# A change to a kernel

A Trainium2 kernel in Tile. Each change is traced through the code before it is run; then its result is given, and at the end why.

## The inputs

From the reference program:

~~~python
D_MODEL = 1024
BATCH = 1
SEQ = 1024
DEPTH = 1
CHUNK = 64
LEFT_CHUNKS = 8
BAND = (LEFT_CHUNKS + 1) * CHUNK
ATT_HEADS = 8
ATT_HEAD_DIM = 64
ATT_WIDTH = ATT_HEADS * ATT_HEAD_DIM
MAX_REL_DIST = 128
SGU_CHUNK = 128
SGU_GROUPS = 4
SGU_WIDTH = 512
SGU_GROUP_DIM = SGU_WIDTH // SGU_GROUPS
N_BRANCHES = 2
IN_WIDTH = 3 * ATT_WIDTH + 2 * SGU_WIDTH + N_BRANCHES * D_MODEL
D_FF = -(-(8 * D_MODEL) // (3 * 256)) * 256
EPS = 1e-6
_first_inputs = first_inputs
_narrow_inputs = first_inputs
D_PLE = 256
M_HEADS = 4
M_HEAD_DIM = 128
M_WIDTH = M_HEADS * M_HEAD_DIM
M_CONV = 5
M_CHUNK = 64
N_GATE = 4 * M_HEADS
A_HEADS = 8
A_KV_HEADS = 2
A_HEAD_DIM = 64
A_WIDTH = A_HEADS * A_HEAD_DIM
A_KV_WIDTH = A_KV_HEADS * A_HEAD_DIM
A_GROUP = A_HEADS // A_KV_HEADS
WINDOW = 128
A_BLOCK = 128
MIX_WIDTH = M_WIDTH + A_WIDTH
IN_WIDTH_2 = 4 * M_WIDTH + N_GATE + A_WIDTH + 2 * A_KV_WIDTH
D_FF_2 = ((-(-8 * D_MODEL // 3) + 255) // 256) * 256
ALPHA = (2 * DEPTH) ** 0.25
KW = 16
def setup_inputs(seed=0):
    out = dict(first_inputs(seed))
    for name, value in second_inputs(seed + 1).items():
        if name != "x":
            out[name + "_2"] = value
    for name, value in third_inputs(seed + 2).items():
        if name != "x":
            out[name + "_3"] = value
    return out
def setup_inputs(seed=0):
    import zlib
    import numpy as np
    out = dict(_drawn_inputs(seed))
    spreads = {}
    factors = {'conv_b_2': 35.832}
    for name, (base, spread) in spreads.items():
        noise = np.random.default_rng([zlib.crc32(name.encode()), seed]).standard_normal(out[name].shape)
        drawn = base * np.exp(spread * noise) if base else spread * noise
        out[name] = __import__('jax').numpy.asarray(drawn.astype(out[name].dtype))
    for name, factor in factors.items():
        out[name] = (out[name] * factor).astype(out[name].dtype)
    return out
~~~

## The kernel

This version passes the check below. Parts that the changes do not touch are left out, as marked.

~~~python
import math
from contextlib import ExitStack
import numpy as np
import concourse.bass as bass
import concourse.tile as tile
from concourse import mybir
from concourse._compat import with_exitstack
F32 = mybir.dt.float32
F32R = mybir.dt.float32r
AF = mybir.ActivationFunctionType
ALU = mybir.AluOpType
AX = mybir.AxisListType
PSUM = bass.MemoryType.PSUM
DRAM = bass.MemoryType.DRAM
P = 128
S = 1024
D = 1024
NT = S // P
KD = D // P
HS = S // 2
F_TILES = 2816 // P
LAST = 4
BIG = 1e30
EPS = 1e-6
@with_exitstack
def kernel_body(ctx: ExitStack, tc: tile.TileContext, a, out, blocks=(1, 2, 3)):
    nc = tc.nc
    mm = nc.tensor.matmul
# ... lines 29 to 32 left out
    def pool(name, bufs=1, space=None, side=None, c=ctx):
        kw = {} if space is None else {"space": space}
        if side:
            kw["side"] = side
        if space is not DRAM:
            kw["reuse_waits"] = "tile"
        return c.enter_context(tc.tile_pool(name=name, bufs=bufs, **kw))
    def f(ap):
        return ap.bitcast(F32)
    def row_bcast(src, n, off=0):
        return bass.AP(tensor=src.tensor, offset=src.offset + off, ap=[[0, P], [1, n]])
# ... lines 44 to 47 left out
    sq_c = const.tile([P, 4, P], F32, name="sq_c")
    nc.scalar.dma_start(sq_c, a["squares"])
    ident = sq_c[:, 0]
    mhalf = const.tile([P, 1], F32, name="mhalf")
    nc.vector.memset(mhalf, -0.5)
    eps_c = const.tile([P, 1], F32, name="eps_c")
    nc.vector.memset(eps_c, EPS)
    cols = const.tile([P, a["cols"].shape[1]], F32, name="cols")
    nc.scalar.dma_start(cols, a["cols"])
    COL = a["col_at"]
    half = const.tile([P, COL["halved"]], F32, name="half")
    nc.vector.tensor_scalar(out=half, in0=cols[:, 0:COL["halved"]], scalar1=0.5, scalar2=None, op0=ALU.mult)
    def col(name, i, src=None):
        o = COL[name] + i
        return (cols if src is None else src)[:, o:o + 1]
    def weight(src, pl=wp, bufs=4):
        raw = wp.tile([P, 1024], F32, name="w_raw", tag="w_raw", bufs=2)
        nc.sync.dma_start(raw, src)
        hi = pl.tile([P, 1024], F32R, name="w_hi", tag="w_hi", bufs=bufs)
        lo = pl.tile([P, 1024], F32R, name="w_lo", tag="w_lo", bufs=bufs)
        nc.vector.tensor_copy(hi, raw)
        nc.gpsimd.tensor_tensor(out=lo, in0=raw, in1=f(hi), op=ALU.subtract)
        return hi, lo
    def mm3(out_, terms, start=True, stop=True):
        n = len(terms)
        for i, ((lh, ll), (rh, rl)) in enumerate(terms):
            mm(out_, lh, rh, start=start and i == 0, stop=False)
            mm(out_, lh, rl, start=False, stop=False)
            mm(out_, ll, rh, start=False, stop=stop and i == n - 1)
    lane, turn = ["any"], [0]
    def mmtile(tag=None, bufs=2, shape=(P, 512)):
        if tag is None:
            tag = lane[0]
            if tag == "any":
                turn[0] += 1
                tag = ("mm", "mf", "mm")[turn[0] % 3]
            bufs = {"mm": 2, "mf": 1, "co": 3}[tag]
            if tag == "co":
                return pl_s[0].tile(list(shape), F32, name=tag, tag=tag, bufs=bufs)
        return ps.tile(list(shape), F32, name=tag, tag=tag, bufs=bufs)
    class on:
        def __init__(self, name):
            self.name = name
        def __enter__(self):
            self.old, lane[0] = lane[0], self.name
        def __exit__(self, *_):
            lane[0] = self.old
    def kslice(w, k, n=P):
        return tuple(t[:, k * n:(k + 1) * n] for t in w)
    def xslice(x, k, c0, c1):
        return tuple(t[:, k, c0:c1] for t in x)
    def fm(w, xh, nk=KD, k0=0, pt=None, start=True, stop=True):
        pt = mmtile() if pt is None else pt
        mm3(pt, [(kslice(w, k0 + k), xslice(xh, k, 0, HS)) for k in range(nk)], start, stop)
        return pt
    def split(hi, lo, src, scale=1.0, bias=None, eng=nc.vector):
        if bias is None:
            act(out=hi, in_=src, func=AF.Copy, scale=scale)
            if scale == 1.0:
                eng.tensor_tensor(out=lo, in0=src, in1=f(hi), op=ALU.subtract)
            else:
                stt(out=lo, in0=src, scalar=scale, in1=f(hi), op0=ALU.mult, op1=ALU.subtract)
        else:
            act(out=hi, in_=src, func=AF.Identity, bias=bias)
            stt(out=lo, in0=src, scalar=bias, in1=f(hi), op0=ALU.add, op1=ALU.subtract)
    def rstd_of(pl, ssum, n, eps, tag="rstd"):
        r = pl.tile([P, 1], F32, name=tag, tag=tag, bufs=4)
        ts(out=r, in0=ssum, scalar1=1.0 / n, scalar2=eps, op0=ALU.mult, op1=ALU.add)
        nc.gpsimd.tensor_tensor(out=r, in0=r, in1=mhalf, op=ALU.pow)
        return r
    def to_fm(xn, x_fm, t, nk=KD):
        hi, lo = x_fm[t // 4]
        c0 = (t % 4) * P
        for g in range(0, nk, 4):
            pt = mmtile("tr", 2)
            for j in range(4):
                nc.tensor.transpose(pt[:, j * P:(j + 1) * P], xn[:, (g + j) * P:(g + j + 1) * P], ident)
            pv = pt.rearrange("p (a b) -> p a b", a=4)
            split(hi[:, g:g + 4, c0:c0 + P], lo[:, g:g + 4, c0:c0 + P], pv)
    def rms_rows(pl, xt, gain, dst, tag="junk"):
        junk = pl.tile([P, D], F32, name="junk", tag=tag, bufs=1)
        ssum = pl.tile([P, 1], F32, name="ssum", tag="ssum", bufs=4)
        act(out=junk, in_=xt, func=AF.Square, accum_out=ssum)
        r = rstd_of(pl, ssum, D, EPS)
        stt(out=dst, in0=xt, scalar=r, in1=gain, op0=ALU.mult, op1=ALU.mult)
    class Staged:
        def __init__(self, *stages):
            self.stages, self.at, self.items = stages, 0, []
        def __call__(self, *item):
            if item:
                self.items.append(item)
            for k in range(len(self.stages) - 1, -1, -1):
                if 0 <= self.at - k < len(self.items):
                    self.stages[k](*self.items[self.at - k])
            self.at += 1
        def flush(self):
            for _ in self.stages[1:]:
                self()
    class FM:
        def __init__(self, parts):
            self.at = [(p_, j) for p_ in parts for j in range(p_.shape[1])]
        def __getitem__(self, idx):
            p_, k, c = idx
            if isinstance(k, slice):
                part, j = self.at[k.start]
                return part[p_, j:j + k.stop - k.start, c]
            part, j = self.at[k]
            return part[p_, j, c]
    def four(t):
        return t.rearrange("p (k c) -> p k c", c=HS)
    def fm_half(unit, tag):
        return tuple(FM([four(unit(f"{tag}{j}{g}")) for g in range(2)]) for j in range(2))
    def units(pl, n, tag="unit"):
        def unit(name):
            return pl.tile([P, 2048], F32R, name=name, tag=tag, bufs=n)
        return unit
    def same(dst, src, hf):
        return dst[:, hf * HS:(hf + 1) * HS], src
    def to_grid(dst, src, hf):
        d = dst.rearrange("p (c r) -> p c r", r=16)[:, :, 8 * hf:8 * hf + 8]
        return d, src.rearrange("p (r c) -> p c r", r=8)
    def same_rev(dst, src, hf):
        return dst[:, (1 - hf) * HS:(2 - hf) * HS], src[:, ::-1]
    def to_grid_rev(dst, src, hf):
        d, s = to_grid(dst, src, 1 - hf)
        return d, s[:, ::-1, ::-1]
    def heads_q(dst, src, hf, bias=None, view=same, eng=nc.vector):
        for h in range(2):
            o = 64 * h
            hi, sv = view(dst[o:o + 64, h], src[o:o + 64], hf)
            lo, _ = view(dst[64 - o:128 - o, h], src[o:o + 64], hf)
            split(hi, lo, sv, bias=None if bias is None else bias[o:o + 64], eng=eng)
    def heads_k(dst, dlo, src, hf, bias=None, view=same, dup=False):
# ... lines 181 to 199 left out
    def heads_v(dst, vt, nb=NT):
        for g in range(0, nb, 4):
            pt = mmtile("tr", 2)
            for j in range(4):
                nc.tensor.transpose(pt[:, j * P:(j + 1) * P], vt[:, (g + j) * P:(g + j + 1) * P], ident)
            pv = pt.rearrange("p (b h d) -> p h b d", b=4, h=2)
            split(dst[:, :, g:g + 4, 0:64], dst[:, :, g:g + 4, 64:128], pv)
    def attend(*args, **kw):
        for _ in attend_steps(*args, **kw):
            pass
    def attend_steps(pl, qs, qh, ks, kl, vs, bias_of, blocks_of, dst_of, smax=640, sink=None,
               act_norm=False, deep=False, rev=False):
        extra = 1 if sink is not None else 0
        for u in range(NT // 2):
# ... lines 214 to 216 left out
            if not act_norm:
                pth, ptl = (pl.tile([P, nb, 2 * P], F32R, name=n, tag=n, bufs=1) for n in ("pth", "ptl"))
            else:
                pth, ptl = (wp.tile([P, nb, 2 * P], F32R, name=n, tag=n, bufs=4) for n in ("w_hi", "w_lo"))
            for z in range(2):
# ... lines 222 to 226 left out
                sp = pl_s[0].tile([P, np_, 512], F32, name="sp", tag="sp", bufs=(3 if deep else 2) if smax < 512 else 1)
# ... lines 228 to 234 left out
                st = pl.tile([P, smax + extra], F32, name="st", tag="st", bufs=3 if act_norm else 2)
                nmax = pl.tile([P, 1], F32, name="nmax", tag="nmax", bufs=4)
# ... lines 237 to 243 left out
                ssum = pl.tile([P, 1], F32, name="ssum", tag="ssum", bufs=4)
# ... lines 245 to 253 left out
                    pt = mmtile("tr", 2)
# ... lines 255 to 259 left out
            pv = mmtile("mm", 2)[:, :2 * P] if deep else pl_s[0].tile([P, 2 * P], F32, name="pv", tag="pv", bufs=1)
# ... lines 261 to 269 left out
            part = pl.tile([64, 2 * P], F32, name="part", tag="part", bufs=1)
# ... lines 271 to 278 left out
    def ffn(pl, x_fm, acc, w_in, w_out, before_last, done, group=2):
        pend = None
        def up(fi):
            at = tuple(pl.tile([P, S], F32R, name=f"act_{j}", tag=f"act_{j}", bufs=4) for j in ("hi", "lo"))
            wg, wu = weight(w_in[fi]), weight(w_in[F_TILES + fi])
            for hf in range(2):
                g = fm(wg, x_fm[hf])
                u = fm(wu, x_fm[hf])
                sg = pl.tile([P, HS], F32, name="sg", tag="sg", bufs=1)
# ... lines 288 to 292 left out
            return at
        def down(fis, ats, done=None):
            ws = [weight(w_out[fi]) for fi in fis]
            for t in range(NT):
                for n in range(2):
                    pt = mmtile()
                    mm3(pt, [(tuple(x[:, t * P:(t + 1) * P] for x in at), kslice(w, n, 512))
                             for at, w in zip(ats, ws)])
                    h = acc[t][:, n * 512:(n + 1) * 512]
                    tt(out=h, in0=h, in1=pt, op=ALU.add)
                if done:
                    done(t)
# ... lines 305 to 316 left out
    def tm(x_fm, t, ws, c0=0, n=512, nk=2, width=512, pt=None, start=True, stop=True, k0=0):
        pt = mmtile() if pt is None else pt
        hi, lo = x_fm[t // 4]
        r = slice((t % 4) * P, (t % 4 + 1) * P)
        terms = []
        for j, w in enumerate(ws):
            for k in range(nk):
                kk = k0 + j * nk + k
                terms.append(((hi[:, kk, r], lo[:, kk, r]),
                              tuple(x[:, k * width + c0:k * width + c0 + n] for x in w)))
        mm3(pt[:, :n], terms, start, stop)
        return pt
    def block1(x_src, begin, finish):
# ... lines 330 to 332 left out
        def new_fm(tag):
            return [fm_half(unit, f"{tag}{hf}") for hf in range(2)]
# ... lines 335 to 337 left out
        attT = rp.tile([P, 4, S], F32, name="attT")
        with ExitStack() as c:
            np1 = pool("norm1", c=c)
            gain = np1.tile([P, D], F32, name="gain")
            for t in range(NT):
                xt = np1.tile([P, D], F32, name="xt", tag="xt", bufs=4)
# ... lines 344 to 346 left out
                xn = np1.tile([P, D], F32, name="xn", tag="xn", bufs=2)
                rms_rows(np1, xt, gain, xn)
                to_fm(xn, x_fm, t)
        gates_d = dram.tile([16, P, S], F32, name="gates_d")
        with ExitStack() as c:
# ... lines 352 to 354 left out
            for hp in range(4):
# ... lines 356 to 359 left out
                kl = ap_.tile([P, S], F32R, name="kl", tag="kl", bufs=2)
                vt = ap_.tile([P, S], F32, name="vt", tag="vt", bufs=1)
# ... lines 362 to 368 left out
                for h in range(2):
                    hd = 2 * hp + h
                    bias = ap_.tile([P, 640], F32, name="bias", tag="bias", bufs=2)
# ... lines 372 to 376 left out
                    def dst_of(u, src, hp=hp, h=h):
                        return attT[64 * h:64 * h + 64, hp, u * 256:(u + 1) * 256], src
# ... lines 379 to 381 left out
                for ci in ((0, 1, 2), (3, 4, 5, 6), (7, 8, 9, 10), (11, 12, 13, 14, 15))[hp]:
                    wg = weight(a["w_in"][16 + ci])
                    for hf in range(2):
                        with on("mf"):
                            pt = fm(wg, x_fm[hf])
                        go = ap_.tile([P, HS], F32, name="go", tag="go", bufs=2)
# ... lines 388 to 391 left out
        with ExitStack() as c:
            sp_ = pool("sgu", c=c)
            bs_b = sp_.tile([P, 512], F32, name="bs_b")
            nc.scalar.dma_start(bs_b, row_bcast(a["sgu_b"], 512))
            lg = sp_.tile([P, 512], F32, name="lg")
            nc.scalar.dma_start(lg, row_bcast(a["sgu_norm_gain"], 512))
            lb = sp_.tile([P, 512], F32, name="lb")
            nc.scalar.dma_start(lb, row_bcast(a["sgu_norm_bias"], 512))
            wsT = sp_.tile([P, 4, P], F32, name="wsT")
# ... lines 401 to 404 left out
            vln = sp_.tile([P, NT, 512], F32, name="vln")
            uT = sp_.tile([P, 4, S], F32, name="uT")
# ... lines 407 to 416 left out
            for g in range(4):
                for hf in range(2):
# ... lines 419 to 422 left out
                    mx = sp_.tile([P, 4, P], F32, name="mx", tag="mx", bufs=2)
# ... lines 424 to 429 left out
        with ExitStack() as c:
            bp = pool("br", c=c)
            att_u = [tuple(bp.tile([P, 4, HS], F32R, name=f"att{hf}{j}") for j in range(2)) for hf in range(2)]
# ... lines 433 to 437 left out
            for ci in range(8):
                w = weight(a["w_br"][ci])
                for hf in range(2):
                    gs = []
                    for b in range(2):
                        g = bp.tile([P, HS], F32, name="gt", tag="gt", bufs=4)
# ... lines 444 to 454 left out
        h = [hp_.tile([P, D], F32, name=f"h{t}") for t in range(NT)]
        h_fm = new_fm("h1")
        with ExitStack() as c:
            np1 = pool("norm2", c=c)
            gain = np1.tile([P, D], F32, name="gain")
# ... lines 460 to 463 left out
            def norm(t):
                xns[t] = np1.tile([P, D], F32, name="xn", tag="xn", bufs=2)
                rms_rows(np1, h[t], gain, xns[t])
# ... lines 467 to 477 left out
        def before_last():
            mo.close()
            nxt.append(begin())
            np1 = pool("norm3", c=mp)
            gain = np1.tile([P, D], F32, name="gain")
            nc.scalar.dma_start(gain, row_bcast(a["norm_final"], D))
            nxt.append((np1, gain))
        done = Staged(lambda t: rms_rows(*(nxt[1][0], h[t], nxt[1][1], h[t])),
                      *(lambda t, fn=fn: fn(t, h[t], nxt[0], nxt[1][0]) for fn in finish))
        with ExitStack() as c:
            fp = pool("ffn1", side="right", c=c)
            ffn(fp, h_fm, h, a["w_ffn_in"], a["w_ffn_out"], before_last, done)
        mp.close()
        return nxt[0]
    def layer_norm(pl, src, dst, n, eps, g, b):
        nch = (n + 511) // 512
        st = pl.tile([P, nch, 6], F32, name="bn_st", tag="bn_st", bufs=3)
        for i in range(nch):
            nc.vector.bn_stats(out=st[:, i], in_=src[:, i * 512:(i + 1) * 512])
        mv = pl.tile([P, 2], F32, name="bn_mv", tag="bn_mv", bufs=4)
        nc.vector.bn_aggr(out=mv, in_=st)
        r = rstd_of(pl, mv[:, 1:2], 1, eps, "lrstd")
        ts(out=dst, in0=src, scalar1=mv[:, 0:1], scalar2=r, op0=ALU.subtract, op1=ALU.mult)
        if g is not None:
            tt(out=dst, in0=dst, in1=g, op=ALU.mult)
            (nc.gpsimd if n == D else nc.vector).tensor_tensor(out=dst, in0=dst, in1=b, op=ALU.add)
    ALPHA = 2.0 ** 0.25
    x2_d = dram.tile([S, D], F32, name="x2_d")
    def begin2():
        st = ExitStack()
        unit = units(pool("m2", c=st), 8)
        return st, [fm_half(unit, f"x2{hf}") for hf in range(2)]
    def finish1(t, ht, nxt, pl):
        nc.sync.dma_start(x2_d[t * P:(t + 1) * P], ht)
        to_fm(ht, nxt[1], t)
    mix_d = dram.tile([4, P, S], F32, name="mix_d")
    pj_d = [dram.tile([P, S], F32, name=f"pj_d{j}") for j in range(6)]
    pp_d = dram.tile([2, NT, P, HS], F32, name="pp_d")
    rows_d = dram.tile([2, 8, S], F32, name="rows_d")
    dec_d = dram.tile([8, 8], F32, name="dec_d")
    late = []
    def flush():
        while late:
            nc.sync.dma_start(*late.pop(0))
    def gqa(unit, unitb, h):
        with ExitStack() as c:
            gp = pool("gqa", c=c)
            pl_s[0] = pool("s2", space=PSUM, c=c)
            far = gp.tile([P, 384], F32, name="far")
            nc.scalar.dma_start(far, a["far"])
            sink = gp.tile([P, 8], F32, name="sink")
            nc.scalar.dma_start(sink, row_bcast(a["attn_sink_2"], 8))
            ts(out=sink, in0=sink, scalar1=-1.0, scalar2=None, op0=ALU.mult)
            def staged(src):
                r = wp.tile([P, S], F32, name="w_raw", tag="w_raw", bufs=2)
                nc.sync.dma_start(r, src)
                return r
            def halves(x):
                return [x[:, hf * HS:(hf + 1) * HS] for hf in range(2)]
# ... lines 537 to 542 left out
            def load_q(hp):
                qs = two(gp.tile([P, 2048], F32R, name="qs", tag="qs", bufs=1) if hp % 2 else unitb("qs"))
                for hf, v in enumerate(halves(staged(pj_d[2 + hp]))):
                    heads_q(qs, v, hf, eng=nc.gpsimd if hp else nc.vector)
                return qs
            qs = load_q(0)
            flush()
            mixa, mixb = ([tuple(four(unit(f"mix{i}{hf}{j}")) for j in range(2)) for hf in range(2)] for i in range(2))
            load_fm(mixa, mix_d, 4, nc.gpsimd)
            for t in range(NT):
                nc.sync.dma_start(h[t], x2_d[t * P:(t + 1) * P])
            for hp in range(4):
                aT = gp.tile([P, S], F32, name="aT", tag="aT", bufs=2)
                for hh in range(2):
                    hd = 2 * hp + hh
                    kv = hd // 4
                    bias = gp.tile([P, 384], F32, name="bias", tag="bias", bufs=2)
                    nc.gpsimd.tensor_scalar(out=bias, in0=far, scalar1=-(2.0 ** (2 - hd)), scalar2=None, op0=ALU.mult)
                    def bias_of(t):
                        return bias[:, (P if t == 0 else 0):(256 if t == NT - 1 else 384)]
                    def dst_of(u, src, aT=aT, hh=hh):
                        return aT[64 * hh:64 * hh + 64, u * 256:(u + 1) * 256], src
# ... lines 565 to 573 left out
                if hp < 2:
                    n = hp
                    ws = [weight(a["w_out_2"][n, j]) for j in range(2)]
                    for t in range(NT):
                        with on("mf"):
                            pt = tm(mixa, t, ws)
                        hs_ = h[t][:, n * 512:(n + 1) * 512]
                        stt(out=hs_, in0=hs_, scalar=ALPHA, in1=pt, op0=ALU.mult, op1=ALU.add)
        return mixb
    def ple_proj(pl):
        p = [weight(a["p_2"][k]) for k in range(2)]
        for n in range(2):
            w = weight(a["w_ple_proj_2"][n, 0])
            for t in range(NT):
                pt = mmtile()
                mm3(pt, [(kslice(x, t), kslice(w, k, 512)) for k, x in enumerate(p)])
                o = pl.tile([P, HS], F32, name="pj", tag="pj", bufs=2)
                act(out=o, in_=pt, func=AF.Copy)
                nc.scalar.dma_start(pp_d[n, t], o)
    def mlstm(x_fm):
        rs = ExitStack()
        lc = pool("mcols", side="right", c=rs)
        acols = lc.tile([P, NT, 2, 4], F32, name="acols")
        wacols = lc.tile([P, NT, 2, 4], F32, name="wacols")
        emcols = lc.tile([P, NT, 2, 4], F32, name="emcols")
        dec = lc.tile([P, 2, 4, NT], F32, name="dec")
        KS = 128.0 ** -0.5
        with ExitStack() as c:
            rp = pool("rows", c=c)
            def row(name):
                return rp.tile([64, S], F32, name=name)
# ... lines 605 to 620 left out
            def scan(o, d0, d1, op0, op1):
                sc = nc.vector.tensor_tensor_scan
                sc(out=o[0:4], data0=d0[0:4], data1=d1[0:4], initial=0.0, op0=op0, op1=op1)
                r = slice(None, None, -1)
                sc(out=o[32:36, r], data0=d0[32:36, r], data1=d1[32:36, r], initial=0.0, op0=op0, op1=op1)
# ... lines 626 to 631 left out
            mp_ = rp.tile([64, NT], F32, name="mp_")
            ml = rp.tile([64, NT], F32, name="ml")
# ... lines 634 to 639 left out
            def to_cols(dst, src):
                pt = mmtile("tr", 2)
                for ci in range(NT):
                    nc.tensor.transpose(pt[:, ci * 64:(ci + 1) * 64], src[:, ci * P:(ci + 1) * P], ident[0:64, 0:64])
                nc.vector.tensor_copy(dst, pt.rearrange("p (c d r) -> p c d r", c=NT, d=2)[:, :, :, 0:4])
            def bc(x):
                return x.unsqueeze(2).to_broadcast([64, NT, P])
# ... lines 647 to 668 left out
        for tag, n, bufs in (("xp", S + 4, 2), ("qk", S, 3), ("th", S, 1), ("kw0", S, 1), ("kw1", S, 1)):
            lp.tile([P, n], F32, name=tag, tag=tag, bufs=bufs)
        vt = lp.tile([P, NT, 4, V1], F32, name="vt")
        nc.gpsimd.memset(vt[:, :, :, P:V1], 1.0)
        wv = [weight(a["w_v_2"][j]) for j in range(4)]
        for t in range(NT):
            pt = tm(x_fm, t, wv)
            act(out=vt[:, t, :, 0:P], in_=pt.rearrange("p (h d) -> p h d", h=4), func=AF.Copy)
        lane[0] = "mm"
        for h in range(4):
            qk = []
            for j in (h, 4 + h):
                w = weight(a["w_in_2"][j])
                xp = lp.tile([P, S + 4], F32, name="xp", tag="xp", bufs=2)
# ... lines 683 to 686 left out
                y = lp.tile([P, S], F32, name="qk", tag="qk", bufs=3)
                th = lp.tile([P, S], F32, name="th", tag="th", bufs=1)
# ... lines 689 to 698 left out
            st = [lp.tile([P, NT, V1], F32, name=f"st{d}", tag=f"st{d}") for d in range(2)]
            W = [lp.tile([P, S], F32, name=f"W{d}", tag=f"W{d}") for d in range(2)]
            qw = [lp.tile([P, S], F32, name=f"qw{d}", tag=f"qw{d}") for d in range(2)]
            kw = [lp.tile([P, S], F32, name=f"kw{d}", tag=f"kw{d}") for d in range(2)]
            hm = lp.tile([P, NT, P], F32, name="hm", tag="hm", bufs=1)
# ... lines 704 to 714 left out
            for g in range(2):
                pt = mmtile("tr", 2)
                for j in range(4):
                    ci = 4 * g + j
                    nc.tensor.transpose(pt[:, j * P:(j + 1) * P], k[:, ci * P:(ci + 1) * P], ident)
                p3 = pt.rearrange("p (c t) -> p c t", t=P)
                for d in range(2):
                    tt(out=kw3[d][:, 4 * g:4 * g + 4], in0=p3,
                       in1=wacols[:, 4 * g:4 * g + 4, d, h].unsqueeze(2).to_broadcast([P, 4, P]), op=ALU.mult)
            for d in range(2):
                order = list(range(NT)) if d == 0 else list(range(NT - 1, -1, -1))
                prev = None
                for i, ci in enumerate(order[:-1]):
                    nx = order[i + 1]
                    pt = mmtile()
                    mm(pt[:, :V1], kw3[d][:, ci], vt[:, ci, h], start=True, stop=True)
                    if i == 0:
                        nc.vector.tensor_copy(st[d][:, nx], pt[:, :V1])
                    else:
                        stt(out=st[d][:, nx], in0=st[d][:, ci], scalar=dec[:, d, h, ci:ci + 1], in1=pt[:, :V1],
                            op0=ALU.mult, op1=ALU.add)
            for g in range(2):
                pt = mmtile()
                for j in range(4):
                    sl = slice((4 * g + j) * P, (4 * g + j + 1) * P)
                    mm(pt[:, j * P:(j + 1) * P], k[:, sl], q[:, sl], start=True, stop=True)
                for d in range(2):
                    w = W[d][:, g * 512:(g + 1) * 512]
                    stt(out=w, in0=pt, scalar=0.25 * KS, in1=w, op0=ALU.mult, op1=ALU.mult)
            for d in range(2):
                zero = 0 if d == 0 else NT - 1
                for c0 in range(0, NT, 3):
                    n = min(3, NT - c0)
                    pt = mmtile()
                    p3 = pt[:, :480].rearrange("p (c e) -> p c e", c=3)
                    for j in range(n):
                        ci = c0 + j
                        mm(p3[:, j, :V1], W3[d][:, ci], vt[:, ci, h], start=True, stop=ci == zero)
                        if ci != zero:
                            mm(p3[:, j, :V1], qw[d][:, ci * P:(ci + 1) * P], st[d][:, ci], start=False, stop=True)
                    dn = lp.tile([P, 3], F32, name="dn", tag="dn", bufs=4)
                    act(out=dn[:, :n], in_=p3[:, :n, P], func=AF.Abs)
                    tt(out=dn[:, :n], in0=dn[:, :n], in1=emcols[:, c0:c0 + n, d, h], op=ALU.max)
                    nc.vector.reciprocal(out=dn[:, :n], in_=dn[:, :n])
                    rb = dn[:, :n].unsqueeze(2).to_broadcast([P, n, P])
                    if d == 0:
                        tt(out=hm[:, c0:c0 + n], in0=p3[:, :n, 0:P], in1=rb, op=ALU.mult)
                    else:
                        h2 = lp.tile([P, 3, P], F32, name="h2", tag="h2", bufs=1)
                        tt(out=h2[:, :n], in0=p3[:, :n, 0:P], in1=rb, op=ALU.mult)
                        nc.gpsimd.tensor_tensor(out=hm[:, c0:c0 + n], in0=hm[:, c0:c0 + n], in1=h2[:, :n], op=ALU.add)
            wo = weight(a["w_in_2"][14 + h])
            so = lp.tile([P, S], F32, name="so", tag="so", bufs=2)
            lane[0] = "mf"
            for hf in range(2):
                act(out=so[:, hf * HS:(hf + 1) * HS], in_=fm(wo, x_fm[hf]), func=AF.Tanh, scale=0.5)
            ts(out=so, in0=so, scalar1=1.0, scalar2=0.5, op0=ALU.add, op1=ALU.mult)
            lane[0] = "mm"
            mv = lp.tile([P, NT, 2], F32, name="mv", tag="mv")
            rs_ = lp.tile([P, NT], F32, name="rs_", tag="rs_")
            for ci in range(NT):
                bs = lp.tile([P, 6], F32, name="bs", tag="bs", bufs=2)
# ... lines 777 to 783 left out
            hT = lp.tile([P, S], F32, name="hT", tag="hT", bufs=2)
            for g in range(2):
                pt = mmtile("tr", 2)
                for j in range(4):
                    nc.tensor.transpose(pt[:, j * P:(j + 1) * P], hm[:, 4 * g + j], ident)
                sl = slice(g * HS, (g + 1) * HS)
                stt(out=hT[:, sl], in0=pt, scalar=col("mlstm_norm_g_2", h), in1=so[:, sl], op0=ALU.mult, op1=ALU.mult)
            late.append((mix_d[h], hT))
            lane[0] = "mf"
            for j in ((0, 1), (2,), (3,), (4, 5))[h]:
                w = weight(a["w_in_2"][(12, 13, 8, 9, 10, 11)[j]])
                for hf in range(2):
                    pj = lp.tile([P, HS], F32, name="pj", tag="pj", bufs=2)
                    act(out=pj, in_=fm(w, x_fm[hf]), func=AF.Copy)
                    nc.scalar.dma_start(pj_d[j][:, hf * HS:(hf + 1) * HS], pj)
            lane[0] = "mm"
        with on("mf"):
            ple_proj(lp)
        lane[0] = "any"
        rs.close()
    def load_fm(r, src, nk, eng=nc.vector):
        for k in range(nk):
            for hf in range(2):
                hi, lo = (x[:, k, 0:HS] for x in r[hf])
                nc.sync.dma_start(f(lo), src[k][:, hf * HS:(hf + 1) * HS])
                act(out=hi, in_=f(lo), func=AF.Copy)
                eng.tensor_tensor(out=lo, in0=f(lo), in1=f(hi), op=ALU.subtract)
    def block2(x2, begin, finish):
# ... lines 812 to 819 left out
        h = [hp_.tile([P, D], F32, name=f"h{t}") for t in range(NT)]
        mix = gqa(unit, unitb, h)
        x_fm = [fm_half(u, "y2") for u in (unitb, unit)]
        with ExitStack() as c:
            np_ = pool("ln1", c=c)
            g, b = (np_.tile([P, D], F32, name=n) for n in ("lng", "lnb"))
            nc.scalar.dma_start(g, row_bcast(a["ln1_g_2"], D))
            nc.scalar.dma_start(b, row_bcast(a["ln1_b_2"], D))
            wss = [[weight(a["w_out_2"][n, j]) for j in range(2, 4)] for n in range(2)]
            def rows(t):
                for n, ws in enumerate(wss):
                    pt = tm(mix, t, ws)
                    hh = h[t][:, n * 512:(n + 1) * 512]
                    tt(out=hh, in0=hh, in1=pt, op=ALU.add)
            def cols_of(t):
                to_fm(h[t], x_fm, t)
                act(out=h[t], in_=h[t], func=AF.Copy, scale=ALPHA)
            st = Staged(rows, lambda t: layer_norm(np_, h[t], h[t], D, 1e-5, g, b), cols_of)
            for t in range(NT):
                st(t)
            st.flush()
        nxt = []
        def before_last():
            mo.close()
            nxt.append(begin())
            np_ = pool("ln2", c=hs)
            g, b = (np_.tile([P, D], F32, name=n) for n in ("lng", "lnb"))
            nc.scalar.dma_start(g, row_bcast(a["ln2_g_2"], D))
            nc.scalar.dma_start(b, row_bcast(a["ln2_b_2"], D))
            nxt.append((np_, g, b))
        with ExitStack() as c:
            pp = pool("ple", c=c)
            for n in range(2):
                ws = [weight(a["w_ple_gate_2"][n, j]) for j in range(4)]
                for t in range(NT):
                    pb = pp.tile([P, HS], F32, name="pb", tag="pb", bufs=4)
                    nc.sync.dma_start(pb, pp_d[n, t])
                    pa = tm(x_fm, t, ws)
                    sg = pp.tile([P, HS], F32, name="sg", tag="sg", bufs=2)
# ... lines 859 to 861 left out
                    nc.gpsimd.tensor_tensor(out=hh, in0=hh, in1=sg, op=ALU.add)
        done = Staged(lambda t: layer_norm(nxt[1][0], h[t], h[t], D, 1e-5, *nxt[1][1:]),
                      *(lambda t, fn=fn: fn(t, h[t], nxt[0], nxt[1][0]) for fn in finish))
        with ExitStack() as c:
            fp = pool("ffn2", side="right", c=c)
            ffn(fp, x_fm, h, a["w_ffn_in_2"], a["w_ffn_out_2"], before_last, done)
        hs.close()
        return nxt[0]
    x3_d = dram.tile([S, D], F32, name="x3_d")
    y_d = dram.tile([KD, P, S], F32, name="y_d")
    z_d = dram.tile([KD, P, S], F32, name="z_d")
    cv_d = dram.tile([4, P, S], F32, name="cv_d")
    rpb_d = dram.tile([8, 16, 31 * 16], F32, name="rpb_d")
    g3, xn3 = [None], {}
    def begin3():
        st = ExitStack()
        unit = units(pool("m4", c=st), 8)
        return st, [fm_half(unit, f"x3{hf}") for hf in range(2)]
    def finish2(t, ht, nxt, pl):
        if t == 0:
            g3[0] = pl.tile([P, D], F32, name="g3")
            nc.scalar.dma_start(g3[0], row_bcast(a["ln_g_3"], D))
        nc.sync.dma_start(x3_d[t * P:(t + 1) * P], ht)
        xn3[t] = pl.tile([P, D], F32, name="xn", tag="xn", bufs=3)
        rms_rows(pl, ht, g3[0], xn3[t])
    def finish2_fm(t, ht, nxt, pl):
        to_fm(xn3.pop(t), nxt[1], t)
    def group_norm_gate(pl, items, tag="sq"):
        rs, zs = [], []
        for v, hf, k, gain, dst in items:
            sq = pl.tile([P, HS], F32, name="sq", tag=tag, bufs=1)
            act(out=sq, in_=v, func=AF.Square)
            pt = mmtile()
            mm(pt, sq_c[:, 1], sq, start=True, stop=True)
            z = pl.tile([P, HS], F32, name="z", tag="z", bufs=2)
            nc.scalar.dma_start(z, z_d[k, :, hf * HS:(hf + 1) * HS])
            r = pl.tile([P, HS], F32, name="gr", tag="gr", bufs=2)
            nc.vector.tensor_copy(r, pt)
            rs.append(r)
            zs.append(z)
        for r in rs:
            act(out=r, in_=r, func=AF.Ln, scale=1.0 / 64, bias=eps_c)
        for r in rs:
            act(out=r, in_=r, func=AF.Exp, scale=-0.5)
        for z in zs:
            th = pl.tile([P, HS], F32, name="sq", tag=tag, bufs=1)
            act(out=th, in_=z, func=AF.Tanh, scale=0.5)
            stt(out=z, in0=th, scalar=1.0, in1=z, op0=ALU.add, op1=ALU.mult)
        for (v, hf, k, gain, dst), r, z in zip(items, rs, zs):
            stt(out=r, in0=v, scalar=gain, in1=r, op0=ALU.mult, op1=ALU.mult)
            if dst is None:
                nc.gpsimd.tensor_tensor(out=r, in0=r, in1=z, op=ALU.mult)
                nc.sync.dma_start(y_d[k, :, hf * HS:(hf + 1) * HS], r)
            else:
                tt(out=r, in0=r, in1=z, op=ALU.mult)
                split(dst[0], dst[1], r)
    def block3(x3, begin, finish):
        x_st, x_fm = x3
        w3 = a["w_in_3"]
        TAP, PAD = 31, 15
        POOL_TAPS = 10
# ... lines 923 to 926 left out
        nas, us = ExitStack(), ExitStack()
        np_ = pool("na", side="right", c=nas)
        pl_s[0] = pool("s3", space=PSUM, c=nas)
        mask = np_.tile([P, 768], F32, name="mask")
        nc.scalar.dma_start(mask, a["na_mask"])
        cp = pool("conv", side="right", c=us)
        def glu(i):
            wb, wa = weight(w3[4 + i]), weight(w3[i])
            u = cp.tile([P, S + 2 * PAD], F32, name="u", tag="u", bufs=2)
            nc.gpsimd.memset(u[:, 0:PAD], 0.0)
            nc.gpsimd.memset(u[:, S + PAD:], 0.0)
            for hf in range(2):
                sg = cp.tile([P, HS], F32, name="sg", tag="sg", bufs=1)
                act(out=sg, in_=fm(wb, x_fm[hf]), func=AF.Tanh, scale=0.5, bias=col("b_in_3", 4 + i, half))
                ts(out=sg, in0=sg, scalar1=1.0, scalar2=0.5, op0=ALU.add, op1=ALU.mult)
                stt(out=u[:, PAD + hf * HS:PAD + (hf + 1) * HS], in0=fm(wa, x_fm[hf]), scalar=col("b_in_3", i), in1=sg,
                    op0=ALU.add, op1=ALU.mult)
                yield 1
            return u
        def dwconv(i, u):
            y = cp.tile([P, S], F32, name="cy", tag="cy", bufs=2)
            y2 = cp.tile([P, S], F32, name="y2", tag="y2")
            for k in range(TAP):
                w = col("dw_w_3", 4 * k + i)
                src = u[:, k:k + S]
                if k == 0:
                    ts(out=y, in0=src, scalar1=w, scalar2=col("dw_b_3", i), op0=ALU.mult, op1=ALU.add)
                elif k < TAP - POOL_TAPS:
                    stt(out=y, in0=src, scalar=w, in1=y, op0=ALU.mult, op1=ALU.add)
                elif k == TAP - POOL_TAPS:
                    act(out=y2, in_=src, func=AF.Copy, scale=w)
                else:
                    pr = cp.tile([P, S], F32, name="pr", tag="pr", bufs=1)
                    act(out=pr, in_=src, func=AF.Copy, scale=w)
                    nc.gpsimd.tensor_tensor(out=y2, in0=y2, in1=pr, op=ALU.add)
            tt(out=y, in0=y, in1=y2, op=ALU.add)
            nc.sync.dma_start(cv_d[i], y)
        def conv_branch(cp2, hf):
            n_fm = tuple(cp2.tile([P, 4, HS], F32R, name=f"cn{j}", tag=f"cn{j}") for j in range(2))
            for t in range(4):
                cv = cp2.tile([P, 4, P], F32, name="cv", tag="cv", bufs=2)
                c0 = (4 * hf + t) * P
                nc.scalar.dma_start(cv, cv_d[:, :, c0:c0 + P].rearrange("i p c -> p i c"))
                pt = mmtile("tr", 2)
                for i in range(4):
                    nc.tensor.transpose(pt[:, i * P:(i + 1) * P], cv[:, i], ident)
                xn = cp2.tile([P, 512], F32, name="xn", tag="xn", bufs=2)
                layer_norm(cp2, pt, xn, 512, EPS, None, None)
                pt = mmtile("tr", 2)
                for i in range(4):
                    nc.tensor.transpose(pt[:, i * P:(i + 1) * P], xn[:, i * P:(i + 1) * P], ident)
                sl = cp2.tile([P, 4, P], F32, name="sl", tag="sl", bufs=1)
                for i in range(4):
                    act(out=sl[:, i], in_=pt[:, i * P:(i + 1) * P], func=AF.Identity, scale=col("cln_g_3", i),
                        bias=col("cln_b_3", i))
                sl = sl.rearrange("p i c -> p (i c)")
                act(out=xn, in_=sl, func=AF.Tanh, scale=0.5)
                stt(out=sl, in0=xn, scalar=1.0, in1=sl, op0=ALU.add, op1=ALU.mult)
                hi, lo = (x[:, :, t * P:(t + 1) * P] for x in n_fm)
                split(hi, lo, sl.rearrange("p (i c) -> p i c", i=4), scale=0.5)
                yield 1
            for i in range(0, 4, 2):
                wpw = weight(a["pw_w"][i // 2])
                items = []
                for j in range(2):
                    pv = fm(wpw, n_fm, nk=4, k0=4 * j)
                    v = cp2.tile([P, HS], F32, name="v", tag=("cv", "xn")[i // 2], bufs=2)
                    act(out=v, in_=pv, func=AF.Identity, bias=col("pw_b_3", i + j))
                    items.append((v, hf, i + j, col("gn_conv_g_3", i + j, half), None))
                    yield 1
                group_norm_gate(cp2, items, "sl")
        def zgate(pl, i):
            j = 8 + i if i < 4 else 20 + i
            wz = weight(w3[j])
            for hf in range(2):
                zr = pl.tile([P, HS], F32, name="zr", tag="zr", bufs=2)
                act(out=zr, in_=fm(wz, x_fm[hf]), func=AF.Identity, bias=col("b_in_3", j))
                nc.sync.dma_start(z_d[i, :, hf * HS:(hf + 1) * HS], zr)
                yield 1
        pend = []
        def na_pair(hp):
            wq, wk, wv = (weight(w3[j * 4 + hp]) for j in (3, 4, 5))
            qs = np_.tile([P, 2, S], F32R, name="qs", tag="qs", bufs=1)
            ks = np_.tile([P, 2, S], F32R, name="ks", tag="ks", bufs=1)
            kl = np_.tile([P, S], F32R, name="kl", tag="kl", bufs=1)
            vs = np_.tile([P, 2, NT, P], F32R, name="vs", tag="vs", bufs=1)
            vt = np_.tile([P, S], F32, name="vt", tag="vt", bufs=1)
            for hf in range(2):
                heads_q(qs, fm(wq, x_fm[hf]), hf, col("b_in_3", 12 + hp), to_grid_rev)
            for hf in range(2):
                heads_k(ks, kl, fm(wk, x_fm[hf]), hf, col("b_in_3", 16 + hp), to_grid)
            if pend:
                na_gate(*pend.pop(), None)
            for hf in range(2):
                d, sv = to_grid(vt, fm(wv, x_fm[hf]), hf)
                act(out=d, in_=sv, func=AF.Identity, bias=col("b_in_3", 20 + hp))
            heads_v(vs, vt)
            yield "in"
            aT = np_.tile([P, S], F32, name="aT", tag="vt", bufs=1)
            for h in range(2):
                hd = 2 * hp + h
                hk = np_.tile([P, 384], F32, name="hk", tag="hk", bufs=1)
                nc.scalar.dma_start(hk, bass.AP(tensor=rpb_d.tensor, offset=rpb_d.offset + hd * 16 * 496,
                                                ap=[[16, 8], [496, 16], [1, 384]]))
                bias = np_.tile([P, 768], F32, name="bias", tag="bias", bufs=1)
                for j in range(2):
                    sl = slice(384 * j, 384 * (j + 1))
                    stt(out=bias[:, sl], in0=hk, scalar=8.0, in1=mask[:, sl], op0=ALU.mult, op1=ALU.add)
                def bias_of(t):
                    o = 0 if t in (0, NT - 1) else 384
                    return bias[:, o + (P if t == 0 else 0):o + (256 if t == NT - 1 else 384)]
                def dst_of(u, src, aT=aT, h=h):
                    o = aT[64 * h:64 * h + 64].rearrange("p (r c) -> p c r", c=64)[:, 16 * u:16 * u + 16]
                    return o, src.rearrange("p (c r) -> p c r", r=16)
                yield from attend_steps(np_, qs[:, h], qs[64 * h:64 * h + 64, h], ks[:, h], kl[64 * h:64 * h + 64], vs[:, h],
                                        bias_of, lambda t: (max(0, t - 1), min(NT, t + 2)), dst_of, smax=384, rev=True)
            pend.append((hp, aT))
        def na_gate(hp, aT, last):
            group_norm_gate(np_, [(aT[:, hf * HS:(hf + 1) * HS], hf, 4 + hp, col("gn_att_g_3", hp, half),
                                   [x[:, 0] for x in last[hf]] if last else None) for hf in range(2)])
        def weave(main, fills, n=8, bank="mf"):
            m, done, left = sum(c for _, c in fills), 0, [g for g, _ in fills]
            for i, _ in enumerate(main):
                while left and done * n < (i + 1) * m:
                    with on(bank):
                        if next(left[0], None) is None:
                            left.pop(0)
                        else:
                            done += 1
            for g in left:
                with on(bank):
                    for _ in g:
                        pass
        def conv_in(i):
            u = yield from glu(i)
            dwconv(i, u)
        lane[0] = "mm"
        for i in range(2):
            weave((), [(conv_in(i), 2)])
        p0 = na_pair(0)
        next(p0)
        weave(p0, [(conv_in(2), 2), (conv_in(3), 2), (zgate(np_, 4), 2), (zgate(np_, 0), 2)])
        us.close()
        with ExitStack() as c:
            cp2 = pool("conv2", side="right", c=c)
            p1 = na_pair(1)
            next(p1)
            weave(p1, [(zgate(np_, i), 2) for i in (5, 1, 2, 3)] + [(conv_branch(cp2, 0), 8)])
            p2 = na_pair(2)
            next(p2)
            weave(p2, [(zgate(np_, 6), 2), (zgate(np_, 7), 2), (conv_branch(cp2, 1), 8)])
            p3 = na_pair(3)
            next(p3)
        x_st.close()
        with ExitStack() as c:
            yp = pool("y3", c=c)
            unit = units(yp, 4)
            sev = [yp.tile([P, 3, HS], F32R, name="y3", tag="y3", bufs=4) for _ in range(4)]
            last = [[yp.tile([P, 1, HS], F32R, name="y7", tag="y7", bufs=4) for j in range(2)] for hf in range(2)]
            y_fm = [tuple(FM([four(unit("y3a")), sev[2 * hf + j], last[hf][j]]) for j in range(2)) for hf in range(2)]
            load_fm(y_fm, y_d, KD - 1)
            h = [yp.tile([P, D], F32, name=f"h{t}") for t in range(NT)]
            for t in range(NT):
                nc.scalar.dma_start(h[t], x3_d[t * P:(t + 1) * P])
            def w_out(t, n, ws, **kw):
                hh = h[t][:, n * 512:(n + 1) * 512]
                tt(out=hh, in0=hh, in1=tm(y_fm, t, ws, **kw), op=ALU.add)
            def known():
                for n in range(2):
                    ws = [weight(a["w_out_3"][n, j]) for j in range(3)]
                    for t in range(NT):
                        w_out(t, n, ws)
                        yield 1
            weave(p3, [(known(), 16)], bank="any")
            lane[0] = "any"
            na_gate(*pend.pop(), last)
            g = np_.tile([P, D], F32, name="fg", tag="qs", bufs=1)
            nc.scalar.dma_start(g, row_bcast(a["final_g_3"], D))
            ws = [weight(a["w_out_3"][n, 3]) for n in range(2)]
            for t in range(NT):
                for n in range(2):
                    w_out(t, n, ws[n:n + 1], k0=6)
                rms_rows(np_, h[t], g, h[t], "ks")
                finish[0](t, h[t])
        nas.close()
    def to_out(t, ht, *_):
        nc.sync.dma_start(out[t * P:(t + 1) * P], ht)
    def start(nxt, finish):
        with tc.tile_pool(name="xin", bufs=2) as pl:
            for t in range(NT):
                xt = pl.tile([P, D], F32, name="xt")
                nc.sync.dma_start(xt, a["x"][t * P:(t + 1) * P])
                for fn in finish:
                    fn(t, xt, nxt, pl)
        return nxt
# ... lines 1122 to 1124 left out
    for b, body in ((1, block1), (2, block2), (3, block3)):
        if b not in blocks:
            continue
        n = b + 1 if b + 1 in blocks else 4
        if nxt is None:
            nxt = a["x"] if b == 1 else start(begin[b](), finish[b])
        nxt = body(nxt, begin[n], finish[n])
def _fm(w):
    k, n = w.shape
    return w.reshape(k // P, P, n // P, P).transpose(2, 1, 0, 3).reshape(n // P, P, k)
def _tm(w):
    k, n = w.shape
    return w.reshape(k // 256, 2, P, n // 512, 512).transpose(3, 0, 2, 1, 4).reshape(n // 512, k // 256, P, 1024)
def _colv(v):
    return v.reshape(-1, P).T
def _layout(i, x=None):
# ... lines 1141 to 1181 left out
    cs = [(n, _colv(g(n)[0].reshape(-1))) for n in ("b_gate", "b_in_3", "gn_conv_g_3", "gn_att_g_3")]
    halved = sum(c.shape[1] for _, c in cs)
    cs += [("bg_2", bg), ("conv_w_2", _colv(g("conv_w_2")[0].reshape(-1))), ("conv_b_2", _colv(g("conv_b_2")[0])),
          ("mlstm_norm_g_2", _colv(g("mlstm_norm_g_2")[0]))]
# ... lines 1186 to 1207 left out
_NAMES = ["squares", "cols", "x", "norm_mix", "w_in", "w_vs", "rel", "sgu_norm_gain", "sgu_norm_bias", "sgu_wT", "sgu_b",
# ... lines 1209 to 1212 left out
def kernel(**inputs):
# ... lines 1214 to 1216 left out
    data, at = _layout(inputs)
    nc = _bacc.Bacc("TRN2", target_bir_lowering=False, num_devices=1)
    arrays, args = {}, {"col_at": at}
    for name in _NAMES:
        v = data[name]
        arrays[f"in_{name}_dram"] = v
        args[name] = nc.dram_tensor(f"in_{name}_dram", v.shape, mybir.dt.from_np(v.dtype), kind="ExternalInput").ap()
    out = nc.dram_tensor("out_0_dram", (S, D), F32, kind="ExternalOutput").ap()
    with _tile.TileContext(nc, schedule_with_timeline_sim=True) as tc:
        kernel_body(tc, args, out)
    r = _run(nc, [arrays], core_ids=[0])
    return r.results[0]["out_0_dram"].reshape(1, S, D)
~~~

## The check

Each version is built for the chip and then run in the instruction-level simulator with its race detector on. The run must end, and the outputs must be finite and agree with the reference within bounds. A version can fail by a data race, a semaphore race, a deadlock, NaN or inf, wrong values, a read of memory that it has not written, or a refusal by the build. The simulator fills memory that was never written with NaN and refuses most reads of bytes that still belong to an earlier tile. Tile gives a tile its slot at its first write; tiles of one tag take their slots in the order in which the code first writes them, while other ready work may be reordered; a deadlock over slots is found when the kernel is built.

## Change 1, to the kernel above

~~~diff
--- before.py
+++ after.py
@@ -961,18 +961,18 @@
                     nc.gpsimd.tensor_tensor(out=y2, in0=y2, in1=pr, op=ALU.add)
             tt(out=y, in0=y, in1=y2, op=ALU.add)
             nc.sync.dma_start(cv_d[i], y)
-        def conv_branch(cp2, hf):
-            n_fm = tuple(cp2.tile([P, 4, HS], F32R, name=f"cn{j}", tag=f"cn{j}") for j in range(2))
+        def conv_ln(cp2, n_fm, hf):
+            n_fm.extend(cp2.tile([P, 4, HS], F32R, name=f"cn{j}", tag=f"cn{j}") for j in range(2))
             for t in range(4):
                 cv = cp2.tile([P, 4, P], F32, name="cv", tag="cv", bufs=2)
                 c0 = (4 * hf + t) * P
                 nc.scalar.dma_start(cv, cv_d[:, :, c0:c0 + P].rearrange("i p c -> p i c"))
-                pt = mmtile("tr", 2)
+                pt = mmtile()
                 for i in range(4):
                     nc.tensor.transpose(pt[:, i * P:(i + 1) * P], cv[:, i], ident)
                 xn = cp2.tile([P, 512], F32, name="xn", tag="xn", bufs=2)
                 layer_norm(cp2, pt, xn, 512, EPS, None, None)
-                pt = mmtile("tr", 2)
+                pt = mmtile()
                 for i in range(4):
                     nc.tensor.transpose(pt[:, i * P:(i + 1) * P], xn[:, i * P:(i + 1) * P], ident)
                 sl = cp2.tile([P, 4, P], F32, name="sl", tag="sl", bufs=1)
@@ -985,6 +985,7 @@
                 hi, lo = (x[:, :, t * P:(t + 1) * P] for x in n_fm)
                 split(hi, lo, sl.rearrange("p (i c) -> p i c", i=4), scale=0.5)
                 yield 1
+        def conv_pw(cp2, n_fm, hf):
             for i in range(0, 4, 2):
                 wpw = weight(a["pw_w"][i // 2])
                 items = []
@@ -1044,37 +1045,41 @@
         def na_gate(hp, aT, last):
             group_norm_gate(np_, [(aT[:, hf * HS:(hf + 1) * HS], hf, 4 + hp, col("gn_att_g_3", hp, half),
                                    [x[:, 0] for x in last[hf]] if last else None) for hf in range(2)])
-        def weave(main, fills, n=8, bank="mf"):
-            m, done, left = sum(c for _, c in fills), 0, [g for g, _ in fills]
+        def weave(main, *streams):
+            left = [[st[0], [g for g, _ in st[1]], 0, sum(c for _, c in st[1]) / st[2]] for st in streams]
+            def steps(st, upto):
+                while st[1] and (upto is None or st[2] < upto):
+                    with on(st[0]):
+                        if next(st[1][0], None) is None:
+                            st[1].pop(0)
+                        else:
+                            st[2] += 1
             for i, _ in enumerate(main):
-                while left and done * n < (i + 1) * m:
-                    with on(bank):
-                        if next(left[0], None) is None:
-                            left.pop(0)
-                        else:
-                            done += 1
-            for g in left:
-                with on(bank):
-                    for _ in g:
-                        pass
+                for st in left:
+                    steps(st, st[3] * (i + 1))
+            for st in left:
+                steps(st, None)
         def conv_in(i):
             u = yield from glu(i)
             dwconv(i, u)
         lane[0] = "mm"
         for i in range(2):
-            weave((), [(conv_in(i), 2)])
+            weave((), ("mf", [(conv_in(i), 2)], 1))
         p0 = na_pair(0)
         next(p0)
-        weave(p0, [(conv_in(2), 2), (conv_in(3), 2), (zgate(np_, 4), 2), (zgate(np_, 0), 2)])
+        weave(p0, ("mf", [(conv_in(2), 2), (conv_in(3), 2), (zgate(np_, 4), 2), (zgate(np_, 0), 2)], 8))
         us.close()
         with ExitStack() as c:
             cp2 = pool("conv2", side="right", c=c)
+            n_fm = [[], []]
             p1 = na_pair(1)
             next(p1)
-            weave(p1, [(zgate(np_, i), 2) for i in (5, 1, 2, 3)] + [(conv_branch(cp2, 0), 8)])
+            weave(p1, ("mm", [(zgate(np_, i), 2) for i in (5, 1, 2, 3)] + [(conv_pw(cp2, n_fm[0], 0), 4)], 8),
+                  ("mf", [(conv_ln(cp2, n_fm[0], 0), 4)], 5))
             p2 = na_pair(2)
             next(p2)
-            weave(p2, [(zgate(np_, 6), 2), (zgate(np_, 7), 2), (conv_branch(cp2, 1), 8)])
+            weave(p2, ("mm", [(zgate(np_, i), 2) for i in (6, 7)] + [(conv_pw(cp2, n_fm[1], 1), 4)], 8),
+                  ("mf", [(conv_ln(cp2, n_fm[1], 1), 4)], 4))
             p3 = na_pair(3)
             next(p3)
         x_st.close()
@@ -1097,7 +1102,7 @@
                     for t in range(NT):
                         w_out(t, n, ws)
                         yield 1
-            weave(p3, [(known(), 16)], bank="any")
+            weave(p3, ("any", [(known(), 16)], 8))
             lane[0] = "any"
             na_gate(*pend.pop(), last)
             g = np_.tile([P, D], F32, name="fg", tag="qs", bufs=1)
~~~

### Trace

1. The diff, hunk by hunk.
   - `conv_branch` splits into `conv_ln` and `conv_pw`. `n_fm` becomes a caller's list filled by `n_fm.extend(...)` (tags `cn0`, `cn1`, one slot each).
   - In `conv_ln` both `mmtile("tr", 2)` become `mmtile()`, so the PSUM tag follows the lane.
   - `conv_pw` takes the pointwise loop and `group_norm_gate` unchanged; it reads `n_fm` from its argument.
   - `weave` takes streams `(bank, fills, n)`, each with its own count.
   - The calls: two `weave((), ...)`, p0 (one `mf` stream, n 8), p1 and p2 (an `mm` stream plus an `mf` stream), p3 (one `any` stream).

2. The new `weave`. Each entry is `[bank, generators, done, rate]`, and `steps` uses `st[0]`, `st[1]`, `st[2]` and `st[3]` in those roles. For p0 the fills sum to 8, so the rate is 1.0. The old test `done * n < (i + 1) * m` and the new `st[2] < upto` agree: `done < i + 1`. For p3 the rate is 16/8 = 2, as before. With an empty main, `steps(st, None)` runs each generator to its end. `conv_in` returns after its second yield only once `dwconv` has been emitted; that `next` gives None and pops it, so `cv_d[i]` is still written. All the generators used as fills yield 1, never None, so none is popped early.

3. How many trips does main make? `attend_steps` is partly left out, so its yields are not printed. Its outer loop is `for u in range(NT // 2)`, four trips, run for two heads. The earlier default `n=8` fits one yield per trip: 8 per pair after `next(p)` consumes `"in"`. The counts below use 8.

4. The main question: can `conv_pw` read `n_fm` before `conv_ln` has filled it? The `mm` stream is served first in every trip, and nothing but the pacing keeps the two apart.
   For p1 the `mm` stream has 4·2 + 4 = 12 steps, rate 1.5; the `mf` stream has 4, rate 0.8.
   - i=0: mm to 1.5, done 2; mf to 0.8, done 1.
   - i=1: mm to 3.0, done 3; mf to 1.6, done 2.
   - i=2: mm to 4.5, done 5; mf to 2.4, done 3.
   - i=3: mm to 6.0, done 6; mf to 3.2, done 4.
   - i=4: mm to 7.5, done 8; mf to 4.0, nothing more.
   - i=5: mm to 9.0, done 9, which is the first step of `conv_pw`.
   - i=7: mm to 12.0, done 12.
   The fourth `conv_ln` yield follows `split(hi, lo, ...)` for t=3, columns 384 to 511. All of `cn0` and `cn1` are therefore written in program order at i=3, and `fm(wpw, n_fm, nk=4, ...)` first reads them at i=5.

5. The same for p2. The `mm` stream has 2·2 + 4 = 8 steps, rate 1; `mf` has 4 at rate 1. At i=3 mm has done 4 (both zgates), then mf does its fourth step. At i=4 mm wants 5, the spent `zgate` is popped and `conv_pw` starts. It is the tightest spot: one trip after the last split. With `steps` for `mm` first, i=4 still lies after mf's step of i=3, so the read follows the write.

6. The list itself. `conv_pw(cp2, n_fm[0], 0)` is created while the list is empty, but a generator body runs only at its first `next`, and the list object is shared. Afterwards it holds two tiles in order hi, lo. `xslice` builds `tuple(t[:, k, c0:c1] for t in x)`, which takes a list. `hi, lo = (... for x in n_fm)` unpacks exactly two, since p1 uses `n_fm[0]` and p2 `n_fm[1]`.

7. Second use of `cn0`/`cn1`. `conv_ln` for half 1 takes new tiles in the one slot of each tag. `conv_pw` for half 0 ends in p1's final `steps(st, None)`, where the last `group_norm_gate` is emitted. The readers of the old tiles are all emitted before the new first write in p2, so Tile has them to wait on.

8. PSUM tag `mf`, one slot, now carries the transposes. Within a t, the first `pt` is read by `bn_stats` and by `ts(out=dst, in0=src, ...)` in `layer_norm`. The second `pt` is written by transposes of `xn`, which that `ts` writes. The second tile needs the first released, and the release depends only on earlier work: `bn_st`, `bn_mv`, `lrstd` and an `xn` slot of 2. The next t waits for the four `Identity` ACTIVATEs, which read the second tile into `sl`; `sl` waits for the previous t's split. Does any hold close into a cycle? Every wait points backwards in program order, and first writes within a tag keep that order. No later step is needed to free an earlier tile.

9. Tag `mm`, two slots, for zgate and `conv_pw`. `zgate` consumes each `fm` result in one ACTIVATE. `conv_pw` does so into `v` before the next `fm`; `group_norm_gate` copies `pt` to `r` at once. At most two items are alive: `v` in `cv` (2 slots) or `xn` (2), `z` 2, `gr` 2. In `attend_steps` the printed `pv` line takes `mm` only with `deep`, which `na_pair` does not pass. Each tile keeps shape [P, 512] F32 and existing tags, so PSUM and SBUF sizes do not grow.

10. Shared tag `sl`, one slot: `conv_ln` writes it as `sl`, `conv_pw` as `sq` and `th`. Since steps 4 and 5 place all `conv_ln` steps before `conv_pw`, the sequence on `sl`, `cv` and `xn` is the same as in one `conv_branch`. A `v` in `cv` waits for the last transposes of `cv`, already emitted.

11. DRAM order. `conv_pw` of half 0 reads `z_d[0..3]`: 0 is written in p0's weave, 1, 2, 3 earlier in the same `mm` stream. `na_gate` for pair 1 runs in p2's head and needs `z_d[5]`, written first in p1; pair 2 needs `z_d[6]`, written in p2 before p3's head. `conv_ln` reads all of `cv_d`, whose last write is emitted by the end of p0's weave.

12. Weight slots. Only the `mm` stream calls `weight`, one at a time, of 4 slots; `conv_ln` calls none. The three of `na_pair` are read before `yield "in"`.

13. Operand legality. The transposes write F32 into a PSUM bank as before, and PSUM is read by VectorE and ScalarE only; the Trainium skill bars GpSimd from PSUM. The `split` of `sl` reads SBUF and is unchanged.

14. Weighing. The riskiest new access is `conv_pw` reading `n_fm` in a stream served ahead of its producer; it closes by `steps(st, st[3] * (i + 1))` with the rates 1.0 against 1.0 and 1.5 against 0.8. The remaining doubt is the unprinted yields of `attend_steps`. With eight or more, the producer finishes first. The forecast is that the version passes.

Verdict before the run: it passes the check (chance of passing: 90 in 100).

### Result

The version passed the check.

## Why change 1 passed

A near version read memory that it had not written, or went out of bounds:

~~~text
RuntimeError: Attempt to read data for sbuf tensor cn0_22220 (id: 2305) accessed memory that's potentially conflicting with
  - lng_19912 (line 846, id: 2013)
~~~

From that version to this one:

~~~diff
--- before.py
+++ after.py
@@ -1046,6 +1046,6 @@
             group_norm_gate(np_, [(aT[:, hf * HS:(hf + 1) * HS], hf, 4 + hp, col("gn_att_g_3", hp, half),
                                    [x[:, 0] for x in last[hf]] if last else None) for hf in range(2)])
-        def weave(main, *streams, n=8):
-            left = [[bank, [g for g, _ in fills], 0, sum(c for _, c in fills)] for bank, fills in streams]
+        def weave(main, *streams):
+            left = [[st[0], [g for g, _ in st[1]], 0, sum(c for _, c in st[1]) / st[2]] for st in streams]
             def steps(st, upto):
                 while st[1] and (upto is None or st[2] < upto):
@@ -1057,5 +1057,5 @@
             for i, _ in enumerate(main):
                 for st in left:
-                    steps(st, st[3] * (i + 1) / n)
+                    steps(st, st[3] * (i + 1))
             for st in left:
                 steps(st, None)
@@ -1065,8 +1065,8 @@
         lane[0] = "mm"
         for i in range(2):
-            weave((), ("mf", [(conv_in(i), 2)]))
+            weave((), ("mf", [(conv_in(i), 2)], 1))
         p0 = na_pair(0)
         next(p0)
-        weave(p0, ("mf", [(conv_in(2), 2), (conv_in(3), 2), (zgate(np_, 4), 2), (zgate(np_, 0), 2)]))
+        weave(p0, ("mf", [(conv_in(2), 2), (conv_in(3), 2), (zgate(np_, 4), 2), (zgate(np_, 0), 2)], 8))
         us.close()
         with ExitStack() as c:
@@ -1075,10 +1075,10 @@
             p1 = na_pair(1)
             next(p1)
-            weave(p1, ("mm", [(zgate(np_, i), 2) for i in (5, 1, 2, 3)] + [(conv_pw(cp2, n_fm[0], 0), 4)]),
-                  ("mf", [(conv_ln(cp2, n_fm[0], 0), 4)]))
+            weave(p1, ("mm", [(zgate(np_, i), 2) for i in (5, 1, 2, 3)] + [(conv_pw(cp2, n_fm[0], 0), 4)], 8),
+                  ("mf", [(conv_ln(cp2, n_fm[0], 0), 4)], 5))
             p2 = na_pair(2)
             next(p2)
-            weave(p2, ("mm", [(zgate(np_, i), 2) for i in (6, 7)] + [(conv_pw(cp2, n_fm[1], 1), 4)]),
-                  ("mf", [(conv_ln(cp2, n_fm[1], 1), 4)]), n=8)
+            weave(p2, ("mm", [(zgate(np_, i), 2) for i in (6, 7)] + [(conv_pw(cp2, n_fm[1], 1), 4)], 8),
+                  ("mf", [(conv_ln(cp2, n_fm[1], 1), 4)], 4))
             p3 = na_pair(3)
             next(p3)
@@ -1103,5 +1103,5 @@
                         w_out(t, n, ws)
                         yield 1
-            weave(p3, ("any", [(known(), 16)]))
+            weave(p3, ("any", [(known(), 16)], 8))
             lane[0] = "any"
             na_gate(*pend.pop(), last)
~~~

The place most likely to break is `conv_pw`, which the `mm` stream serves before the `mf` stream in every trip, while `conv_ln` in `mf` fills `cn0` and `cn1`. What keeps it right is the per-stream divisor in `sum(c for _, c in st[1]) / st[2]`, with 5 for p1 and 4 for p2.

In p1 the `mm` rate is 12/8 = 1.5, so step 9, the first of `conv_pw`, comes at i=5. At 4/5 = 0.8 the fourth `conv_ln` step comes at i=3. In p2 both rates are 1.0: step 4 of `mf` at i=3, step 5 of `mm` at i=4.

The near version divided every stream by `n=8`. In p1 `mf` then ran at 0.5, so only three steps were done before i=5. `fm(wpw, n_fm, nk=4, ...)` reads all 512 columns, but columns 384 to 511 had not been written. The message fits: the read of `cn0` hits bytes still tied to `lng`, block 2's layer-norm gain. p2 would have met the same (two steps done before i=4; not run).

The rule, from the message: the simulator refuses most reads of a tile's bytes that its own writes have not reached earlier in program order.

On a chip. No chip run of this version is shown, and a pass in the simulator leaves that open.

The trace in hindsight. Steps 4 and 5 decided it; their counts recompute correctly. Step 12 is false as worded: "Only the `mm` stream calls `weight`, one at a time". In p0 the `mf` stream runs `glu`, with `wb, wa = weight(w3[4 + i]), weight(w3[i])`, and in p3 the `any` stream runs `known`, which takes three. It holds only for p1 and p2, so the verdict stands. Step 3 guessed eight trips from left-out lines of `attend_steps`. The pass settles that the main loop gives enough trips for `conv_ln` to finish first; it does not show the exact count.

To carry over. When one generator is split into a producer and a consumer paced in separate streams, step both rates by hand, in service order, and check that the producer's last write is emitted before the consumer's first read.
